# A change to a kernel

A Trainium2 kernel in raw Bass. Each change is traced through the code before it is run; then its result is given, and at the end why.

## The inputs

From the reference program:

~~~python
D_MODEL = 1024
BATCH = 1
SEQ = 512
DEPTH = 1
CHUNK = 64
N_MEM = 256
EPS = 1e-6
ROPE_THETA = 10000.0
NEG = -1e30
A_HEADS = 4
A_DK = 64
A_DV = 2 * A_DK
A_QK_W = A_HEADS * 2 * A_DK
A_WIDTH = A_HEADS * A_DV
Q_BLOCK = 128
B_HEADS = 8
B_DH = 64
B_WIDTH = B_HEADS * B_DH
B_LEFT_CHUNKS = 8
B_MAX_REL = 256
X_HEADS = 4
X_DH = D_MODEL // X_HEADS
D_FF = -(-(8 * D_MODEL) // (3 * 256)) * 256
OFF_QA = 0
OFF_KA = OFF_QA + A_QK_W
OFF_VA = OFF_KA + A_QK_W
OFF_QB = OFF_VA + A_WIDTH
OFF_KB = OFF_QB + B_WIDTH
OFF_VB = OFF_KB + B_WIDTH
OFF_GA = OFF_VB + B_WIDTH
OFF_GB = OFF_GA + D_MODEL
IN_COLS = OFF_GB + D_MODEL
GRID_W = 64
CTX_LEN = 256
D_HYENA = 512
D_GLA = D_MODEL - D_HYENA
GLA_HEADS = 4
GLA_DK = D_GLA // 2
GLA_DV = D_GLA
GLA_HEAD_DK = GLA_DK // GLA_HEADS
GLA_HEAD_DV = GLA_DV // GLA_HEADS
GATE_RANK = 16
GATE_NORMALIZER = 16.0
GLA_CHUNK = 64
SHORT_CONV = 3
FILTER_EMB = 33
FILTER_BANDS = (FILTER_EMB - 1) // 2
FILTER_HIDDEN = 64
FAST_DECAY_PCT = 0.3
def setup_inputs(seed=0):
    out = dict(first_inputs(seed))
    for name, value in second_inputs(seed + 1).items():
        if name != "x":
            out[name + "_2"] = value
    return out
def setup_inputs(seed=0):
    import zlib
    import numpy as np
    out = dict(_drawn_inputs(seed))
    spreads = {}
    factors = {'lam_k1': 3.595,
     'lam_q2': 3.807,
     'rel_bias': 8.0,
     'norm_cross_g': 8.0,
     'norm_mem_g': 6.595,
     'ctx_2': 3.68,
     'c_ctx_2': 4.791,
     'conv_b_2': 3.777,
     'gk_b_fwd_2': 8.0,
     'gk_w_bwd_2': 3.787,
     'gk_b_bwd_2': 8.0,
     'gla_norm_2': 8.0,
     'norm_ffn_g': 5.65,
     'norm_mlp_2': 3.799}
    for name, (base, spread) in spreads.items():
        noise = np.random.default_rng([zlib.crc32(name.encode()), seed]).standard_normal(out[name].shape)
        drawn = base * np.exp(spread * noise) if base else spread * noise
        out[name] = __import__('jax').numpy.asarray(drawn.astype(out[name].dtype))
    for name, factor in factors.items():
        out[name] = (out[name] * factor).astype(out[name].dtype)
    return out
~~~

## The kernel

This version passes the check below. Parts that the changes do not touch are left out, as marked.

~~~python
import collections
from contextlib import ExitStack
import concourse.bass as bass
import numpy as np
from concourse import mybir
ALU = mybir.AluOpType
ACT = mybir.ActivationFunctionType
AX = mybir.AxisListType
F32 = mybir.dt.float32
F32R = mybir.dt.float32r
P = 128
D = 1024
DT = D // P
S = 512
# ... lines 15 to 67 left out
class Own:
    def __init__(self, eng, sem):
        self.eng, self.sem, self.n = eng, sem, 0
    def mark(self, ins):
        ins.then_inc(self.sem, 1)
        self.n += 1
    def settle(self):
        self.eng.wait_ge(self.sem, self.n)
    def step(self, ins):
        self.mark(ins)
        self.settle()
def build(nc, t, out):
    ctx = ExitStack()
    with ctx:
# ... lines 82 to 97 left out
        hH = place("hH", [P, DT, S], F32R)
        hL = place("hL", [P, DT, S], F32R)
# ... lines 100 to 102 left out
        tmp = [place(f"tmp{i}", [P, S]) for i in range(4)]
        ident = place("ident", [P, P])
        ones = place("ones", [P, P])
        swap = place("swap", [P, P])
# ... lines 107 to 124 left out
        qA = z("qA", 0, [P, 4, S])
        kA = z("kA", 8, [P, 4, S])
# ... lines 127 to 132 left out
        rope = z("rope", 64, [P, 2, S])
# ... lines 134 to 231 left out
        ps = ctx.enter_context(nc.psum_tensor("ps", [P, 8, S], F32))
        def bank(i, n=S, m=P):
            return ps[0:m, i, 0:n]
# ... lines 235 to 251 left out
        stages = [
            Stage("rope", 8, DT, columns(w_in)),
# ... lines 254 to 289 left out
        for s_ in stages:
# ... lines 291 to 296 left out
            elif s_.name == "hyp":
                order += [(st[name], i) for name, i in WEAVE]
            elif s_.name == "ogp":
                order += [(s_, 0), (s_, 1), (st["grp"], 0), (s_, 2), (s_, 3)]
            elif s_.name not in ("ada", "uu", "grp"):
                order += [(s_, i) for i in range(s_.n)]
        U_ = [Unit(s_, i, u) for u, (s_, i) in enumerate(order)]
        at = {(un.stage.name, un.i): un for un in U_}
        outs, in_bank, made = 0, {}, collections.Counter()
        for un in U_:
# ... lines 307 to 320 left out
        unit_done = sem("unit_done")
        bank_free = sem("bank_free")
# ... lines 323 to 332 left out
        rot_done, roped, v_turned, v_kept, sig_done = (
            sem(n) for n in ("rot_done", "roped", "v_turned", "v_kept", "sig_done"))
# ... lines 335 to 342 left out
        y_ok, silu_done, mem_in, own_v, own_a, mod_ok = (
            sem(n) for n in ("y_ok", "silu_done", "mem_in", "own_v", "own_a", "mod_ok"))
        ctx_in, gla_in, filt_in = (sem(n) for n in ("ctx_in", "gla_in", "filt_in"))
        og_h, yc_ok, yc_h = (sem(n) for n in ("og_h", "yc_ok", "yc_h"))
        h_ok, y_high, head_n = sem("h_ok"), sem("y_high"), sem("head_n")
# ... lines 348 to 397 left out
        def _(sp):
            sp.dma_start(ident[:], t["k_square"][0]).then_inc(tok_in, 16)
            sp.dma_start(tok[:], t["x"][0].rearrange("(t p) d -> p t d", p=P)).then_inc(tok_in, 16)
            for k, dst in enumerate((swap, anti)):
# ... lines 402 to 410 left out
            sp.dma_start(rope[:], t["k_rope"].rearrange("a p s -> p a s")).then_inc(tables_in, 16)
# ... lines 412 to 425 left out
            sp.wait_ge(unit_done, first_u("up"))
            sp.dma_start(memtok[:], t["mem"][0].rearrange("(t p) d -> p t d", p=P)).then_inc(mem_in, 16)
            load(at["up", 3].u, at["cq", 3].u)
            sp.wait_ge(bank_free, first_out("cq"))
# ... lines 430 to 448 left out
            pool.wait_ge(rel_out, 16)
            pool.dma_start(hankel[:], bass.AP(bias_dram, MAX_REL - P + 1, [[1, P], [768, B_HEADS], [1, S]])).then_inc(rel_back, 16)
            for un in U_:
                s_, n = un.stage, width(un.stage)
                pool.wait_ge(high_done, un.u + 1)
                pool.tensor_tensor(WL[un.slot][:, 0:s_.kt, 0:n], raw[un.slot][:, 0:s_.kt, 0:n],
                                   WH[un.slot][:, 0:s_.kt, 0:n].bitcast(F32),
                                   ALU.subtract).then_inc(low_done, 1)
        @block.scalar
        def _(act):
            own = Own(act, own_a)
            act.wait_ge(const_in, CONSTS_IN)
            def high(u):
                if u >= len(U_):
                    return
                un = U_[u]
                act.wait_ge(slab_in[un.slot], un.turn * 16 + 16)
                if u >= SLOTS:
                    act.wait_ge(unit_done, u - SLOTS + 1)
                s_, n = un.stage, width(un.stage)
                act.activation(WH[un.slot][:, 0:s_.kt, 0:n], raw[un.slot][:, 0:s_.kt, 0:n],
                               ACT.Copy).then_inc(high_done, 1)
            def follow(name, after=None, lo=0):
                for i in range(lo, st[name].n):
                    high(at[name, i].u + SLOTS)
                    if after:
                        after(at[name, i])
            def prep_tile(n, n0, k, dst, squares):
                act.wait_ge(x_t, n0 + k + 1)
                if k >= 2:
                    act.wait_ge(x_acc, n0 + k - 1)
                act.activation(dst, bank(3 + k % 2, n), ACT.Copy).then_inc(x_c, 1)
                act.wait_ge(x_c, n0 + k + 1)
                act.activation(squares[k % 2][:, 0:n], dst, ACT.Square).then_inc(x_sq, 1)
            def prep(tiles, n0, keep):
                for k in range(DT):
                    prep_tile(tiles * P, n0, k, keep[:, k, :], tmp[2:4])
            def root_table():
                own.step(act.activation(warm[:], ones[:, 0:1], ACT.Sqrt))
            def stat(name, dst, n=S):
                root_table()
                act.wait_ge(stat_v, stat_no[name] + 1)
                act.activation(dst[:, 0:n], tmp[3][:, 0:n], ACT.Sqrt).then_inc(stat_r, 1)
            def squared(un, g=None, second=None):
                name, i = un.stage.name, un.i
                act.wait_ge(bank_free, un.out + 1)
                if i >= 2:
                    act.wait_ge(res[name], i - 1)
                act.activation(tmp[i % 2][:], x[:, i, :], ACT.Square).then_inc(res_sq[name], 1)
                if second:
                    act.activation(tmp[2 + i % 2][:], x[:, i, :], ACT.Square, scale=vcol(second, i)).then_inc(res_sq[name], 1)
                if g:
                    act.activation(hH[:, i, :], x[:, i, :], ACT.Identity, scale=vcol(g, i)).then_inc(res_high[name], 1)
            prep(ST, 0, x)
            act.wait_ge(vec_ok, 1)
            for k in range(DT):
                act.activation(hH[:, k, :], x[:, k, :], ACT.Identity, scale=vcol("norm_mix_g", k)).then_inc(mix_high, 1)
            stat("x", r)
            for u in range(SLOTS):
                high(u)
            for h in range(B_HEADS):
                act.wait_ge(rel_mm, h + 1)
                act.activation(bias_t[:, h, :], bank(5 + h % 2), ACT.Copy, scale=float(B_DH) ** 0.5).then_inc(bias_ok, 1)
            act.activation(cS[:, :, 0], vec[:, VEC_AT["c_2"]:VEC_AT["c_2"] + DT], ACT.Silu).then_inc(silu_c, 1)
# ... lines 513 to 519 stand in the diff
                    act.activation(dst[:, 0:tt, i * P:(i + 1) * P],
                                   bank(5 + (n0 + i) % 2, tt * P).rearrange("p (t c) -> p t c", c=P),
                                   ACT.Copy).then_inc(v_kept, 1)
                return one
            def values(name, dst, n0, tt=ST):
                one = keep_v(dst, n0, tt)
                for i in range(st[name].n):
                    high(at[name, i].u + SLOTS)
                    if i >= 1:
                        one(i - 1)
                one(st[name].n - 1)
            values("va", vA, 0)
            values("vb", vB, 4)
            def exp_ab(g):
                kind, n = item(g)
                nk, k = (n % ST + 1) * P, 2 * (n % 4)
                act.wait_ge(maxed["ab"], g + 1)
                if kind == "a":
                    if n >= 4:
                        act.wait_ge(turned["ab"], g - 3)
                    for c in range(2):
                        ins = act.activation(pA[n % 4][:, c, 0:nk], bank(3 + 2 * (n % 2) + c, nk), ACT.Exp,
                                             bias=tiny[:, k + c:k + c + 1], scale=A_DK ** -0.5,
                                             accum_out=tiny[:, 8 + k + c:9 + k + c])
                else:
                    ins = act.activation(pB[n % 4][:, 0:nk], pB[n % 4][:, 0:nk], ACT.Exp,
                                         bias=tiny[:, k:k + 1], scale=1.0, accum_out=tiny[:, 8 + k:9 + k])
                ins.then_inc(exped["ab"], 1)
            def keep_ab(m):
                kind, n = item(m)
                h, qt = n // ST, n % ST
                act.wait_ge(turned["ab"], m + 1)
                if kind == "a" and h >= 2:
                    act.wait_ge(pv_done["ab"], h - 1)
                if kind == "b" and h >= 1:
                    act.wait_ge(pv_done["ab"], A_HEADS + max(h - 1, 0))
                dst = (attA if kind == "a" else attB)[h % 2]
                act.activation(dst[:, 0:qt + 1, qt * P:(qt + 1) * P],
                               bank(7, (qt + 1) * P).rearrange("p (t c) -> p t c", c=P),
                               ACT.Copy).then_inc(kept["ab"], 1)
            for g in range(STEPS):
                if g < AB:
                    exp_ab(g)
                un, part = half_at(g)
                if part:
                    high(un.u + SLOTS)
                if 0 <= g - 2 < AB:
                    keep_ab(g - 2)
                if g == 37:
                    for h in range(A_HEADS):
                        act.wait_ge(head_v, h + 1)
                        act.activation(tmp[h][:], tmp[h][:], ACT.Sqrt).then_inc(head_r, 1)
                if g == AB:
                    act.wait_ge(maxed["ab"], AB)
                    for k in range(4):
                        act.wait_ge(head_n, k + 1)
                        act.activation(yaH[:, k, :], qA[:, k, :], ACT.Copy).then_inc(y_high, 1)
                if g == AB + 2:
                    for k in range(3):
                        act.wait_ge(out_b, k + 1)
                        act.activation(ybH[:, k, :], qB[:, k, :], ACT.Copy).then_inc(y_high, 1)
            act.wait_ge(out_b, 4)
            act.activation(ybH[:, 3, :], qB[:, 3, :], ACT.Copy).then_inc(y_high, 1)
            def memory_high(k):
                prep_tile(MEM, 8, k, mem_t[k % 2][:], mem_sq)
                act.activation(memH[:, k, :], mem_t[k % 2][:], ACT.Identity, scale=vcol("norm_mem_g", k)).then_inc(mem_high, 1)
            for i in range(2 * DT):
                j = i // 2 + i % 2 * DT
                act.wait_ge(bank_free, at["gate", j].out + 1)
                act.activation(gates[:, j, :], gates[:, j, :], ACT.Sigmoid).then_inc(sig_done, 1)
                high(at["up", i].u + SLOTS)
                if i % 2:
# ... lines 592 to 595 left out
                    act.activation(mgH[:, k, :], tmp[1 + 2 * (k % 2)][:], ACT.Copy).then_inc(mg_high, 1)
            memory_high(DT - 1)
            stat("mem", rm, MEM)
            follow("out", lambda un: squared(un, g="norm_cross_g"))
# ... lines 600 to 602 left out
            follow("mk", lo=SLOTS)
# ... lines 604 to 611 left out
            def keep_c(m):
# ... lines 613 to 616 left out
                act.activation(pcT[h % 2][:, :, qt * P:(qt + 1) * P],
                               bank(7, MEM).rearrange("p (t c) -> p t c", c=P), ACT.Copy).then_inc(kept["c"], 1)
            def high_c(h):
                act.wait_ge(pv_done["c"], h + 1)
                for j, b_ in enumerate((2, 6)):
                    ins = act.activation(oH[:, 2 * h + j, :], bank(b_), ACT.Copy)
# ... lines 623 to 639 left out
            follow("co", context)
            stat("ctx", rc, MEM)
            stat("ffn", r)
            def keep_rows(i):
                if i % 4 == 3:
# ... lines 645 to 647 left out
                    act.wait_ge(unit_done, at["ada", i].u + 1)
                    act.activation(rows[b % 2][:], bank(5, S, 4), ACT.Copy).then_inc(row_kept, 1)
                    act.wait_ge(row_kept, b + 1)
                    act.dma_start(mod_dram[:, b * S:(b + 1) * S], rows[b % 2][:]).then_inc(row_out[b % 2], 16)
            for i in range(2 * FT):
                un = at["gu", i]
                high(un.u + SLOTS)
                if i % 2 == 0:
                    act.wait_ge(bank_free, un.out + 1)
                    act.activation(tmp[i // 2 % 3][:], tmp[i // 2 % 3][:], ACT.Silu).then_inc(silu_done, 1)
                else:
                    act.wait_ge(prod_ok, i // 2 + 1)
                    act.activation(fH[:, i // 2, :], tmp[3][:], ACT.Copy).then_inc(f_high, 1)
# ... lines 661 to 684 left out
            def high_ab(un):
                if un.i % 2:
                    tt = un.i // 2
                    act.wait_ge(ab_done, tt + 1)
                    for j in range(2):
                        ins = act.activation(abH[:, j, tt, :], ab[j][:], ACT.Copy)
# ... lines 691 to 694 left out
            follow("dn1", high_ab)
            follow("dn2", lambda un: squared(un, second="norm_final_g"))
# ... lines 697 to 699 left out
            def modulate(n0, n, shift, dh, tiles=range(DT)):
                for k in tiles:
                    modulate_tile(n0, n, shift, dh, k)
            def keep_spec(un, dst, m=P):
                high(un.u + SLOTS)
                act.activation(dst, bank(un.bank, S, m), ACT.Copy).then_inc(bank_free, 1)
            shift_1 = lambda k: mod[:, k, 0:1]
            root_table()
            act.wait_ge(bank_free, at["dn2", 7].out + 1)
# ... lines 709 to 717 left out
            modulate(0, S, shift_1, hH, (0,))
            for i, some in enumerate(((1, 2), (3, 4), (5, 6), (7,))):
                keep_spec(at["sb", i], spec[:, HT + i, :])
                modulate(0, S, shift_1, hH, some)
            follow("qp")
# ... lines 723 to 731 left out
            def keep_gla_v(i):
                act.wait_ge(v_turned, 16 + i + 1)
                c = slice(i * P, (i + 1) * P)
                act.activation(vG[:, :, c], bank(6).rearrange("p (t c) -> p t c", c=P), ACT.Copy)
                act.activation(vGc[:, :, c], bank(7, MEM).rearrange("p (t c) -> p t c", c=P), ACT.Copy).then_inc(v_kept, 1)
# ... lines 737 to 752 left out
            def keep_kend(g):
                act.wait_ge(kend_mm, g + 1)
                act.activation(kendT[g][:], bank(7).rearrange("p (t c) -> p t c", c=P), ACT.Copy)
                act.activation(kendcT[g][:], bank(2, MEM).rearrange("p (t c) -> p t c", c=P), ACT.Copy).then_inc(kend_kept, 1)
# ... lines 757 to 769 left out
            def high_Y(k):
                act.wait_ge(y_t, k + 1)
                act.activation(YH[:, k, :], tmp[2 * (k % 2)][:], ACT.Copy)
                act.activation(YH[:, HT + k, :], tmp[2 * (k % 2) + 1][:], ACT.Copy).then_inc(y_h, 1)
# ... lines 774 to 792 left out
            for s_ in range(len(FILL) + 1):
# ... lines 794 to 807 left out
                if s_ == 8:
                    act.wait_ge(bank_free, at["ogp", 3].out + 1)
# ... lines 810 to 814 left out
                for tt in range(HT):
                    if TURN_STEP[tt] == s_:
                        act.wait_ge(wt_mm, tt + 1)
                        act.activation(wtH[:, tt, :], bank(5 + tt % 2), ACT.Copy).then_inc(wt_h, 1)
# ... lines 819 to 821 left out
            for k in range(HT):
                act.activation(yH[:, HT + k, :], og[:, k, :], ACT.Copy).then_inc(og_h, 1)
            follow("inv")
            act.wait_ge(x_moved, 16)
            act.dma_start(x[:], x_dram[:]).then_inc(x_moved, 16)
            for c in range(HT):
                act.wait_ge(yc_ok, c + 1)
                act.activation(yH[:, c, :], tmp[2 + c % 2][:], ACT.Copy).then_inc(yc_h, 1)
            root_table()
            follow("wo", squared)
            act.wait_ge(stat_v, stat_no["mlp2"] + 1)
            act.activation(tok_r[:, 0:4], tok_r[:, 0:4], ACT.Sqrt).then_inc(tok_rr, 1)
            modulate(16, S, lambda k: mod[:, 24 + k, 0:1], hH)
# ... lines 835 to 839 left out
            def hidden_high(q):
                def one(un):
                    act.wait_ge(bank_free, un.out + 1)
                    act.activation(mH[q % 2][:, un.i, :], tmp[un.i % 3][:], ACT.Square).then_inc(m_high, 1)
                return one
            for name, q in (("m1_0", 0), ("m1_1", 1), ("m2_0", 0), ("m1_2", 2), ("m2_1", 1), ("m1_3", 3),
# ... lines 846 to 848 left out
                follow(name, hidden_high(q) if name[1] == "1" else last_tile if q == 3 else None)
# ... lines 850 to 855 left out
        def _(pe):
            def prep_tile(src, tiles, n0, k):
                if k >= 2:
                    pe.wait_ge(x_c, n0 + k - 1)
                for i in range(tiles):
                    ins = pe.transpose(ps[:, 3 + k % 2, i * P:(i + 1) * P], src[:, i, k * P:(k + 1) * P], ident[:])
                ins.then_inc(x_t, 1)
            def prep(src, tiles, n0):
                for k in range(DT):
                    prep_tile(src, tiles, n0, k)
# ... lines 866 to 878 left out
            def unit(un, rh, rl, n=S, m=P, extra=None):
                pe.wait_ge(high_done, un.u + 1)
                if un.free:
                    pe.wait_ge(bank_free, un.free)
                for dst, rh_, rl_, n_ in [(bank(un.bank, n, m), rh, rl, n)] + ([extra(un)] if extra else []):
                    k, kt = 0, un.stage.kt
                    for w, a in ((WH, rh_), (WH, rl_), (WL, rh_)):
                        if w is WL:
                            pe.wait_ge(low_done, un.u + 1)
                        for q in range(kt):
                            ins = pe.matmul(dst, w[un.slot][:, q, 0:m], a[:, q, :], start=(k == 0), stop=(k == 3 * kt - 1))
                            k += 1
                ins.then_inc(unit_done, 1)
            def half(un, part, rh, rl):
                if part == 0:
                    pe.wait_ge(low_done, un.u + 1)
                    if un.free:
                        pe.wait_ge(bank_free, un.free)
                for q in range(4 * part, 4 * part + 4):
                    for e, (w, a) in enumerate(((WH, rh), (WH, rl), (WL, rh))):
                        ins = pe.matmul(bank(un.bank), w[un.slot][:, q, :], a[:, q, :], start=(q == 0 and e == 0),
                                        stop=(q == DT - 1 and e == 2))
                if part:
                    ins.then_inc(unit_done, 1)
            def begin(un):
                pe.wait_ge(low_done, un.u + 1)
                if un.free:
                    pe.wait_ge(bank_free, un.free)
            def piece(un, rh, rl, some, c0, kt):
                for c, q in enumerate(some, c0):
                    for e, (w, a) in enumerate(((WH, rh), (WH, rl), (WL, rh))):
                        ins = pe.matmul(bank(un.bank), w[un.slot][:, q, :], a[:, q, :],
                                        start=(c == 0 and e == 0), stop=(c == kt - 1 and e == 2))
                if c == kt - 1:
                    ins.then_inc(unit_done, 1)
            def opening(name, rh, rl, order, ready, group):
                first = [at[name, j] for j in range(group)]
                for un in first:
                    begin(un)
                for c, (value, q) in enumerate(order):
                    if value:
                        pe.wait_ge(ready, value)
                    for un in first:
                        piece(un, rh, rl, [q], c, un.stage.kt)
            def after_opening(name, rh, rl, order, ready, group=1):
                opening(name, rh, rl, order, ready, group)
                units(name, rh, rl, S, group)
            def tiles(n0=0, n=DT):
                return [(n0 + k + 1, k) for k in range(n)]
            def units(name, rh, rl, n=S, lo=0, hi=None):
                for i in range(lo, st[name].n if hi is None else hi):
                    unit(at[name, i], rh, rl, n)
            def turn_final(k):
                pe.wait_ge(fin_h, k + 1)
                if k >= 2:
                    pe.wait_ge(fin_c, k - 1)
                for i in range(ST):
                    ins = pe.transpose(ps[:, 3 + k % 2, i * P:(i + 1) * P], tmp[2 + k % 2][:, i * P:(i + 1) * P], ident[:])
                ins.then_inc(fin_t, 1)
            pe.wait_ge(tok_in, 32)
            prep(tok, ST, 0)
            pe.wait_ge(const_in, CONSTS_IN)
            pe.wait_ge(vec_in, 16 * len(VEC_ROWS))
            pe.transpose(ps[:, 0, 0:VEC_SPLIT], vecload[0:VEC_SPLIT, 0, :], ident[0:VEC_SPLIT, 0:VEC_SPLIT])
            n = VECS - VEC_SPLIT
            pe.transpose(ps[:, 1, 0:n], vecload[0:n, 1, :], ident[0:n, 0:n]).then_inc(vec_t, 1)
            stat("x", x_acc, DT)
            pe.wait_ge(rel_back, 16)
            for h in range(B_HEADS):
                if h >= 2:
                    pe.wait_ge(bias_ok, h - 1)
                for b in range(ST):
                    d = ST - 1 - b
# ... lines 952 to 967 stand in the diff
                    pe.wait_ge(v_kept, c - 1)
                for q in range(tt):
                    ins = pe.transpose(ps[:, 5 + c % 2, q * P:(q + 1) * P], tmp[un.i % 2][:, q * P:(q + 1) * P], ident[:])
                ins.then_inc(v_turned, 1)
            def values(name, rh, rl, c0, n=S):
                last_i = st[name].n
                for i in range(last_i + 1):
                    if i < last_i:
                        unit(at[name, i], rh, rl, n)
                    if i >= 1:
                        turn_v(at[name, i - 1], c0 + i - 1, n // P)
            values("va", hH, hL, 0)
            values("vb", hH, hL, 4)
            def score_ab(g):
                kind, n = item(g)
                h, qt = n // ST, n % ST
                nk = (qt + 1) * P
                q = slice(qt * P, (qt + 1) * P)
                if kind == "a":
                    if n >= 2:
                        pe.wait_ge(exped["ab"], g - 1)
                    for c in range(2):
                        rows = slice(64 * c, 64 * c + 64)
                        ins = pe.matmul(ps[:, 3 + 2 * (n % 2) + c, 0:nk], qA[rows, h, q], kA[rows, h, 0:nk],
                                        start=True, stop=True)
                else:
                    if n < 3:
                        pe.wait_ge(exped["ab"], A_ITEMS)
                    else:
                        pe.wait_ge(maxed["ab"], g - 2)
                    rows = slice(64 * (h % 2), 64 * (h % 2) + 64)
                    ins = pe.matmul(bank(3 + n % 3, nk), qB[rows, h // 2, q], kB[rows, h // 2, 0:nk],
                                    start=True, stop=True)
                ins.then_inc(scored["ab"], 1)
            def turn_ab(m):
                kind, n = item(m)
                pe.wait_ge(normed["ab"], m + 1)
                if m:
                    pe.wait_ge(kept["ab"], m)
                src = pA[n % 4][:, 0, :] if kind == "a" else pB[n % 4][:]
                for b in range(n % ST + 1):
                    ins = pe.transpose(ps[:, 7, b * P:(b + 1) * P], src[:, b * P:(b + 1) * P], ident[:])
                ins.then_inc(turned["ab"], 1)
            def weigh_ab(head):
                pe.wait_ge(kept["ab"], ST * (head + 1))
                if head < A_HEADS:
                    h = head
                    if h:
                        pe.wait_ge(out_a, h)
                    v, c, rows, src = vA, slice(h * P, (h + 1) * P), slice(0, P), attA[h % 2]
                else:
                    h = head - A_HEADS
                    if h == 0:
                        pe.wait_ge(out_a, A_HEADS)
                    elif h % 2 == 0:
                        pe.wait_ge(out_b, h // 2)
                    v, c, rows, src = vB, slice(h * B_DH, (h + 1) * B_DH), slice(64 * (h % 2), 64 * (h % 2) + 64), attB[h % 2]
                for b in range(ST):
                    ins = pe.matmul(ps[rows, 2, b * P:S], v[:, b, c], src[:, b, b * P:S],
                                    start=(b == 0), stop=True, skip_group_check=True)
                ins.then_inc(pv_done["ab"], 1)
            pe.wait_ge(roped, 8)
            pe.wait_ge(bias_ok, B_HEADS + 1)
            pe.wait_ge(bank_free, first_out("qkb"))
            for g in range(STEPS):
                if g == 1:
                    pe.wait_ge(v_kept, 8)
                if g == A_ITEMS:
                    pe.wait_ge(bank_free, at["qkb", 7].out + 1)
# ... lines 1037 to 1047 left out
                if un:
                    half(un, part, hH, hL)
# ... lines 1050 to 1054 left out
            for i in range(2 * DT):
                yh, yl = (ybH, ybL) if i % 2 else (yaH, yaL)
                if i == 0:
                    opening("up", yh, yl, tiles(0, 4), y_ok, 1)
# ... lines 1059 to 1062 left out
                unit(at["up", i], yh, yl)
                if i % 2:
                    prep_tile(memtok, 2, 8, i // 2)
            opening("out", mgH, mgL, tiles(), res["up"], 1)
# ... lines 1067 to 1073 left out
            def score_c(n):
# ... lines 1075 to 1077 left out
                if n % ST == 0:
                    pe.wait_ge(bank_free, at["cq", 2 * h + 1].out + 1)
# ... lines 1080 to 1099 left out
            for i in range(3):
                unit(at["cq", i], hH, hL)
# ... lines 1102 to 1104 left out
            for s_ in range(C_ITEMS + 4):
# ... lines 1106 to 1108 left out
                if un:
                    half(un, part, hH, hL)
# ... lines 1111 to 1131 left out
            for i in range(DT):
# ... lines 1133 to 1135 left out
                else:
                    unit(un, oH, oL)
# ... lines 1138 to 1140 left out
            def ada(i):
# ... lines 1142 to 1150 left out
                ins.then_inc(unit_done, 1)
# ... lines 1152 to 1167 left out
            for i in range(2 * FT):
                if i == 0:
                    opening("gu", hH, hL, tiles(), res["co"], 1)
                    stat("ffn", res["co"], DT)
                else:
                    unit(at["gu", i], hH, hL)
                ada(i)
            pe.wait_ge(res["gu"], 15)
            for i in range(8):
                unit(at["dn0", i], fH[:, 0:8], fL[:, 0:8])
# ... lines 1178 to 1182 left out
            for i in range(8):
                unit(at["dn1", i], fH[:, 8:15], fL[:, 8:15])
# ... lines 1185 to 1191 left out
            for i in range(8):
                unit(at["dn2", i], fH[:, 15:22], fL[:, 15:22])
# ... lines 1194 to 1201 left out
            unit(at["sa", 0], abH[:, 0], abL[:, 0])
# ... lines 1203 to 1211 left out
            opening("qp", hH, hL, tiles(), md_ok, 2)
            units("ogp", hH, hL, S, 0, 2)
            pe.wait_ge(md_ok, 2 * DT)
            def with_context(un):
                m = width(un.stage)
                unit(un, hH, hL, S, m, lambda un: (bank(3 + un.bank, MEM, m), cH, cL, MEM))
            def gate_mm(g):
                if g:
                    pe.wait_ge(g_y, g)
                else:
                    pe.wait_ge(bank_free, at["grp", 0].out + 1)
# ... lines 1223 to 1225 left out
            def turn_gla_v(c):
                pe.wait_ge(bank_free, at["vp", c].out + 1)
# ... lines 1228 to 1236 left out
            for i in range(2):
                unit(at["ogp", 2 + i], hH, hL)
# ... lines 1239 to 1247 left out
            def turn_kend(g):
# ... lines 1249 to 1251 left out
                else:
                    pe.wait_ge(v_kept, 20)
                    pe.wait_ge(bank_free, at["vp", 3].out + 1)
# ... lines 1255 to 1327 left out
            for s_, (un, part) in enumerate(FILL):
# ... lines 1329 to 1343 left out
                if part is None:
                    pe.wait_ge(wt_l, HT)
                    unit(un, wtH, wtL)
                else:
                    half(un, part, hH, hL)
            pe.wait_ge(gh_scaled, G_HEADS)
            after_opening("inv", YH, YL, [(k + 1 if not j else 0, HT * j + k) for k in range(HT) for j in range(2)], y_l, 2)
            pe.wait_ge(bank_free, first_out("wo"))
# ... lines 1352 to 1355 left out
            after_opening("wo", yH, yL, [(k + 1, (k + HT) % DT) for k in range(DT)], y2_ok, 2)
# ... lines 1357 to 1360 left out
            for name, q in (("m1_0", 0), ("m1_1", 1), ("m2_0", 0), ("m1_2", 2), ("m2_1", 1), ("m1_3", 3),
                            ("m2_2", 2), ("m2_3", 3)):
                if name == "m1_0":
                    after_opening(name, hH, hL, tiles(2 * DT), md_ok, 2)
                elif name[1] == "1":
                    units(name, hH, hL)
                elif q < 3:
                    after_opening(name, mH[q % 2], mL[q % 2], tiles(DT * q), res["m1"])
                else:
                    opening(name, mH[1], mL[1], tiles(DT * q), res["m1"], 1)
                    for i in range(1, DT):
                        unit(at[name, i], mH[1], mL[1])
                        turn_final(i - 1)
            turn_final(DT - 1)
            pe.wait_ge(res["m2_3"], DT)
            for tt in range(ST):
                ins = pe.matmul(ps[:, 7, tt:tt + 1], acc[:, tt * P:(tt + 1) * P], ones[:, 0:1], start=True, stop=True,
                                skip_group_check=True)
            ins.then_inc(stat_sum, 1)
        @block.vector
        def _(dve):
            own = Own(dve, own_v)
            def taken(un):
                dve.wait_ge(bank_free, un.out + 1)
            def each(name, one, lo=0, hi=None):
                for i in range(lo, st[name].n if hi is None else hi):
                    one(at[name, i])
            def stat(name, n=S, sum_bank=7):
                dve.wait_ge(stat_sum, stat_no[name] + 1)
                own.step(dve.tensor_scalar(tmp[3][:, 0:n], bank(sum_bank, n), 1.0 / D, EPS, ALU.mult, ALU.add))
                dve.reciprocal(tmp[3][:, 0:n], tmp[3][:, 0:n]).then_inc(stat_v, 1)
            def low(src, g, dh, dl):
                return dve.scalar_tensor_tensor(dl, src, g, dh.bitcast(F32), ALU.mult, ALU.subtract)
            def rest(src, dh, dl):
                return dve.tensor_tensor(dl, src, dh.bitcast(F32), ALU.subtract)
            def prep(tiles, n0):
                n = tiles * P
                own.step(dve.memset(acc[:], 0.0))
                for k in range(DT):
                    dve.wait_ge(x_sq, n0 + k + 1)
                    dve.tensor_tensor(acc[:, 0:n], acc[:, 0:n], tmp[2 + k % 2][:, 0:n], ALU.add).then_inc(x_acc, 1)
                    dve.wait_ge(x_acc, n0 + k + 1)
            def keep_final(k):
                dve.wait_ge(fin_t, k + 1)
                dve.tensor_copy(final[:, :, k * P:(k + 1) * P], bank(3 + k % 2).rearrange("p (t c) -> p t c", c=P)).then_inc(fin_c, 1)
            dve.wait_ge(rel_in, 16)
            dve.tensor_copy(rel_ext[:, REL:768], rel_ext[:, REL - 1:REL].to_broadcast([B_HEADS, 768 - REL])).then_inc(rel_ok, 1)
            prep(ST, 0)
            dve.wait_ge(vec_t, 1)
            own.step(dve.tensor_copy(vec[:, 0:VEC_SPLIT], ps[:, 0, 0:VEC_SPLIT]))
            own.step(dve.tensor_copy(vec[:, VEC_SPLIT:VECS], ps[:, 1, 0:VECS - VEC_SPLIT]))
            dve.tensor_scalar(vcol("subln_g"), vcol("subln_g"), 1.0 - LAM_INIT, None, ALU.mult).then_inc(vec_ok, 1)
            dve.wait_ge(vec_ok, 1)
            stat("x")
            for k in range(DT):
                dve.wait_ge(mix_high, k + 1)
                low(x[:, k, :], vcol("norm_mix_g", k), hH[:, k, :], hL[:, k, :]).then_inc(h_ok, 1)
            dve.wait_ge(h_ok, DT)
            dve.wait_ge(tables_in, 80)
            for c in range(2):
                own.step(dve.tensor_tensor(lam_parts[:, 2 * c, :], lam_parts[:, 2 * c, :], lam_parts[:, 2 * c + 1, :], ALU.mult))
                dve.reduce_sum(lam_s[:, c:c + 1], lam_parts[:, 2 * c, :], AX.X).then_inc(lam_ok, 1)
            dve.wait_ge(lam_exp, 1)
            own.step(dve.tensor_tensor(lam_s[:, 6:7], lam_s[:, 3:4], lam_s[:, 2:3], ALU.subtract))
            own.step(dve.tensor_scalar(lam_s[:, 7:8], lam_s[:, 6:7], -LAM_INIT, None, ALU.add))
# ... lines 1426 to 1444 stand in the diff
                    dve.tensor_tensor(dst(un.i), bank(un.bank, n), rr[:, 0:n], ALU.mult).then_inc(bank_free, 1)
                return one
            def values(name, c0, rr=r, n=S):
                for i in range(st[name].n):
                    un = at[name, i]
                    dve.wait_ge(unit_done, un.u + 1)
                    if i >= 2:
                        dve.wait_ge(v_turned, c0 + i - 1)
                    dve.tensor_tensor(tmp[i % 2][:, 0:n], bank(un.bank, n), rr[:, 0:n], ALU.mult).then_inc(bank_free, 1)
                dve.wait_ge(v_turned, c0 + st[name].n)
            dve.wait_ge(silu_c, 2)
            own.step(dve.tensor_scalar(cR[:, :, 0:2], cS[:], 1.0, None, ALU.mult))
            dve.tensor_tensor(cR[:, :, 2:4], cS[:], cR[:, :, 0:2].bitcast(F32), ALU.subtract).then_inc(cond_ok, 1)
            values("va", 0)
            values("vb", 4)
            qk_tile = times_r(lambda i: (qB if i < 4 else kB)[:, i % 4, :])
            gate_tile = times_r(lambda i: gates[:, i, :])
            def evict_ab(g):
                un, part = half_at(g)
                if part:
                    if un.stage.name == "qkb":
                        qk_tile(un)
                        return
                    if un.i == 0:
                        dve.wait_ge(pv_done["ab"], 3)
                    if un.i == 4:
                        dve.wait_ge(pv_done["ab"], 4)
                    gate_tile(un)
            def max_ab(g):
                kind, n = item(g)
                h, qt = n // ST, n % ST
                nk, k = (qt + 1) * P, 2 * (n % 4)
                dve.wait_ge(scored["ab"], g + 1)
                if kind == "a":
                    both = ps[:, 3 + 2 * (n % 2):5 + 2 * (n % 2), 0:nk]
                    own.step(dve.memset(both[0:CHUNK, :, nk - CHUNK:nk], NEG))
                    own.step(dve.tensor_reduce(tiny[:, k:k + 2], both, AX.X, ALU.max))
                    dve.tensor_scalar(tiny[:, k:k + 2], tiny[:, k:k + 2], -(A_DK ** -0.5), None, ALU.mult).then_inc(maxed["ab"], 1)
                else:
                    if n >= 4:
                        dve.wait_ge(turned["ab"], g - 3)
                    own.step(dve.tensor_tensor_reduce(
                        out=pB[n % 4][:, 0:nk], in0=bank(3 + n % 3, nk), in1=bias_t[:, h, S - nk:S],
                        scale=float(B_DH) ** -0.5, scalar=-3.0e38, op0=ALU.add, op1=ALU.max,
                        accum_out=tiny[:, k:k + 1]))
                    dve.tensor_scalar(tiny[:, k:k + 1], tiny[:, k:k + 1], -1.0, None, ALU.mult).then_inc(maxed["ab"], 1)
            def norm_ab(g):
                kind, n = item(g)
                nk, k = (n % ST + 1) * P, 2 * (n % 4)
                dve.wait_ge(exped["ab"], g + 1)
                if kind == "a":
                    p1, p2 = pA[n % 4][:, 0, 0:nk], pA[n % 4][:, 1, 0:nk]
                    own.step(dve.reciprocal(tiny[:, 8 + k:10 + k], tiny[:, 8 + k:10 + k]))
                    own.step(dve.tensor_scalar(p2, p2, tiny[:, 9 + k:10 + k], lam_s[:, 7:8], ALU.mult, ALU.mult))
                    dve.scalar_tensor_tensor(p1, p1, tiny[:, 8 + k:9 + k], p2, ALU.mult, ALU.add).then_inc(normed["ab"], 1)
                else:
                    own.step(dve.reciprocal(tiny[:, 8 + k:9 + k], tiny[:, 8 + k:9 + k]))
                    p = pB[n % 4][:, 0:nk]
                    dve.tensor_scalar(p, p, tiny[:, 8 + k:9 + k], None, ALU.mult).then_inc(normed["ab"], 1)
            def keep_out(head):
                if head < A_HEADS:
                    dve.wait_ge(pv_done["ab"], head + 1)
                    dve.tensor_copy(qA[:, head, :], bank(2)).then_inc(out_a, 1)
                    dve.wait_ge(out_a, head + 1)
                    dve.tensor_tensor(tmp[head][:], qA[:, head, :], qA[:, head, :], ALU.mult).then_inc(head_sq, 1)
                elif head % 2:
                    dve.wait_ge(pv_done["ab"], head + 1)
                    dve.tensor_copy(qB[:, (head - A_HEADS) // 2, :], bank(2)).then_inc(out_b, 1)
            def y_low(k):
                src, yh, yl = (qA, yaH, yaL) if k < 4 else (qB, ybH, ybL)
# ... lines 1515 to 1517 left out
            for g in range(STEPS):
# ... lines 1519 to 1533 left out
                if 39 <= g < 43:
                    h = g - 39
                    dve.wait_ge(head_r, h + 1)
                    dve.scalar_tensor_tensor(qA[:, h, :], qA[:, h, :], vcol("subln_g"), tmp[h][:], ALU.mult, ALU.mult).then_inc(head_n, 1)
# ... lines 1538 to 1545 left out
            def memory_tile(k):
# ... lines 1547 to 1549 left out
                own.mark(low(m, vcol("norm_mem_g", k), memH[:, k, :], memL[:, k, :]))
# ... lines 1551 to 1553 left out
            for k in range(DT):
                for j in range(2):
                    un = at["up", 2 * k + j]
                    dve.wait_ge(unit_done, un.u + 1)
                    dve.wait_ge(sig_done, 2 * k + j + 1)
                    dve.tensor_tensor(tmp[2 * j][:], bank(un.bank), gates[:, j * DT + k, :], ALU.mult).then_inc(bank_free, 1)
                    taken(un)
# ... lines 1561 to 1569 left out
            def residual(name, scale=None, g=None, squares=True, done=None, second=None, after=None):
                if squares:
                    own.step(dve.memset(acc[:], 0.0))
                def one(un):
                    xm = x[:, un.i, :]
                    dve.wait_ge(unit_done, un.u + 1)
                    if scale is None:
                        dve.tensor_tensor(xm, bank(un.bank), xm, ALU.add).then_inc(bank_free, 1)
                    else:
                        dve.scalar_tensor_tensor(xm, bank(un.bank), scale(un.i), xm, ALU.mult, ALU.add).then_inc(bank_free, 1)
                    taken(un)
# ... lines 1581 to 1585 left out
                    if second:
                        own.mark(dve.tensor_tensor(acc2[:], acc2[:], tmp[2 + un.i % 2][:], ALU.add))
                    ins = dve.tensor_tensor(acc[:], acc[:], tmp[un.i % 2][:], ALU.add)
                    if g:
                        own.mark(ins)
                        dve.wait_ge(res_high[done], un.i + 1)
                        ins = low(xm, vcol(g, un.i), hH[:, un.i, :], hL[:, un.i, :])
# ... lines 1593 to 1646 left out
            for p in range(FT):
                gate_un, up_un = at["gu", 2 * p], at["gu", 2 * p + 1]
                dve.wait_ge(unit_done, gate_un.u + 1)
                dve.tensor_tensor(tmp[p % 3][:], bank(gate_un.bank), r[:], ALU.mult).then_inc(bank_free, 1)
                dve.wait_ge(unit_done, up_un.u + 1)
                dve.tensor_tensor(tmp[3][:], bank(up_un.bank), r[:], ALU.mult).then_inc(bank_free, 1)
                taken(up_un)
# ... lines 1654 to 1671 left out
            def filter_rows(un_i):
                tt = un_i // 2
                if un_i % 2 == 0:
                    dve.wait_ge(filt_in, 16 * 10)
                    dve.wait_ge(f_out, tt + 1)
                    for j in range(2):
                        own.mark(dve.tensor_tensor(hb[j][:], bank((3, 6)[tt % 2] + j), decay[:, tt, :], ALU.mult))
                    own.settle()
# ... lines 1680 to 1706 left out
            for c, (name, m, col) in enumerate((("norm_mix_2", 8, 0), ("norm_mix_2", 8, 1), ("norm_mlp_2", 32, 0))):
                own.mark(dve.scalar_tensor_tensor(gain[:, c, :], mod[:, m:m + DT, col], 1.0,
                                                  vec[:, VEC_AT[name]:VEC_AT[name] + DT], ALU.add, ALU.mult))
            own.settle()
# ... lines 1711 to 1740 left out
            modulate(0, x, bank(6), S, 3, lambda k: mod[:, k, 0:1], hH, hL)
            def copy_unit(name, i, dst, scale=1.0, also=None, m=P):
                un = at[name, i]
                dve.wait_ge(unit_done, un.u + 1)
# ... lines 1745 to 1747 left out
                ins.then_inc(bank_free, 1)
            dve.wait_ge(bank_free, at["sb", 3].out + 1)
            dve.memset(spec[0:1, HT, :], 0.0)
            dve.wait_ge(rr_mm, 2)
            for k in range(DT):
                ins = dve.scalar_tensor_tensor(x[:, k, :], x[:, k, :], vcol("norm_final_g", k), bank(5), ALU.mult, ALU.mult)
                if k < DT - 1:
                    own.mark(ins)
# ... lines 1756 to 1770 left out
            def sums(g):
# ... lines 1772 to 1774 left out
                if g < 2:
                    own.mark(dve.tensor_tensor_scan(a[:, 0:S], reset[:], b[:, 0:S], 0.0, ALU.mult, ALU.add))
                else:
                    own.mark(dve.tensor_tensor_scan(a[:, 0:S][:, ::-1], reset[:], b[:, 0:S][:, ::-1], 0.0, ALU.mult, ALU.add))
# ... lines 1779 to 1826 left out
            def conv(un):
# ... lines 1828 to 1833 left out
                dve.scalar_tensor_tensor(d3[:, :, 0:CHUNK - 1], b3[:, :, 1:CHUNK], w[2], d3[:, :, 0:CHUNK - 1],
                                         ALU.mult, ALU.add).then_inc(bank_free, 1)
                if tile >= 8:
                    taken(un)
# ... lines 1838 to 1882 left out
            def product(k):
# ... lines 1884 to 1886 left out
                dve.wait_ge(unit_done, re_un.u + 1)
# ... lines 1888 to 1891 left out
                own.mark(dve.tensor_tensor(re[:], ur, kr, ALU.mult))
                dve.tensor_tensor(im[:], ur, ks, ALU.mult).then_inc(bank_free, 1)
                taken(re_un)
                dve.wait_ge(unit_done, im_un.u + 1)
                if k == 0:
                    own.mark(dve.tensor_tensor(nyq[:], us[0:1, :], nyq[:], ALU.mult))
                own.mark(dve.tensor_tensor(yb[0][:], us, ks, ALU.mult))
                dve.tensor_tensor(yb[1][:], us, kr, ALU.mult).then_inc(bank_free, 1)
                own.settle()
                taken(im_un)
                own.mark(dve.tensor_tensor(re[:], re[:], yb[0][:], ALU.subtract))
# ... lines 1903 to 1928 left out
            def take(un, dst, m=P):
                dve.wait_ge(unit_done, un.u + 1)
                dve.tensor_copy(dst, bank(un.bank, S, m)).then_inc(bank_free, 1)
# ... lines 1932 to 1959 left out
            modulate(16, x, bank(6), S, 2, lambda k: mod[:, 24 + k, 0:1], hH, hL)
            def hidden(q):
                for i in range(DT):
                    un = at[f"m1_{q}", i]
                    dve.wait_ge(unit_done, un.u + 1)
                    dve.tensor_scalar(tmp[i % 3][:], bank(un.bank), 0.0, None, ALU.max).then_inc(bank_free, 1)
                    taken(un)
# ... lines 1967 to 2047 left out
~~~

## The check

Each version is built for the chip and then run in the instruction-level simulator with its race detector on. The run must end, and the outputs must be finite and agree with the reference within bounds. A version can fail by a data race, a semaphore race, a deadlock, NaN or inf, wrong values, a read of memory that it has not written, or a refusal by the build. The simulator fills memory that was never written with NaN and refuses most reads of bytes that still belong to an earlier tile.

## Change 1, to the kernel above

~~~diff
--- before.py
+++ after.py
@@ -513,7 +513,15 @@
             act.activation(cS[:, :, 1], vec[:, VEC_AT["c_ctx_2"]:VEC_AT["c_ctx_2"] + DT], ACT.Silu).then_inc(silu_c, 1)
             act.wait_ge(lam_ok, 2)
             act.activation(lam_s[:, 2:4], lam_s[:, 0:2], ACT.Exp).then_inc(lam_exp, 1)
-            follow("rope")
+            def swapped(un):
+                act.wait_ge(unit_done, un.u + 1)
+                if un.i >= 2:
+                    act.wait_ge(roped, un.i - 1)
+                for b in range(4):
+                    ins = act.activation(tmp[un.i % 2][32 * (b ^ 1):32 * (b ^ 1) + 32, :],
+                                         ps[32 * b:32 * b + 32, un.bank, :], ACT.Copy)
+                ins.then_inc(rot_done, 1)
+            follow("rope", swapped)
             def keep_v(dst, n0, tt=ST):
                 def one(i):
                     act.wait_ge(v_turned, n0 + i + 1)
@@ -952,16 +960,7 @@
                     ins = pe.matmul(ps[:, 5 + h % 2, b * P:(b + 1) * P], hankel[:, h, d * P:(d + 1) * P],
                                     anti[:], start=(b == 0), stop=True, skip_group_check=True)
                 ins.then_inc(rel_mm, 1)
-            for i in range(9):
-                if i == 0:
-                    opening("rope", hH, hL, tiles(), h_ok, 2)
-                elif 1 < i < 8:
-                    unit(at["rope", i], hH, hL)
-                if i >= 1:
-                    pe.wait_ge(bank_free, i)
-                    if i >= 3:
-                        pe.wait_ge(roped, i - 2)
-                    pe.matmul(bank(3 + (i - 1) % 2), swap[:], tmp[(i - 1) % 2][:], start=True, stop=True).then_inc(rot_done, 1)
+            after_opening("rope", hH, hL, tiles(), h_ok, 2)
             def turn_v(un, c, tt=ST):
                 pe.wait_ge(bank_free, un.out + 1)
                 if c >= 2:
@@ -1426,19 +1425,18 @@
             dve.wait_ge(bias_ok, B_HEADS)
             dve.memset(bias_t[0:CHUNK, :, S - CHUNK:S], NEG * float(B_DH) ** 0.5).then_inc(bias_ok, 1)
             dve.wait_ge(stat_r, 1)
-            for i in range(9):
-                if i < 8:
-                    un = at["rope", i]
-                    dve.wait_ge(unit_done, un.u + 1)
-                    dve.tensor_tensor(tmp[i % 2][:], bank(un.bank), r[:], ALU.mult).then_inc(bank_free, 1)
-                    taken(un)
-                if i >= 1:
-                    k = i - 1
-                    dve.wait_ge(rot_done, k + 1)
-                    own.mark(dve.tensor_tensor(tmp[2][:], bank(3 + k % 2), rope[:, 1, :], ALU.mult))
-                    own.step(dve.tensor_tensor(tmp[3][:], tmp[k % 2][:], rope[:, 0, :], ALU.mult))
-                    dve.tensor_tensor((qA if k < 4 else kA)[:, k % 4, :], tmp[2][:], tmp[3][:], ALU.add).then_inc(roped, 1)
-                    dve.wait_ge(roped, k + 1)
+            for k in range(2):
+                own.mark(dve.tensor_tensor(rope[:, k, :], rope[:, k, :], r[:], ALU.mult))
+            own.settle()
+            for k in range(8):
+                un = at["rope", k]
+                dve.wait_ge(unit_done, un.u + 1)
+                dve.wait_ge(rot_done, k + 1)
+                dve.tensor_tensor(tmp[2][:], bank(un.bank), rope[:, 0, :], ALU.mult).then_inc(bank_free, 1)
+                taken(un)
+                own.step(dve.tensor_tensor(tmp[3][:], tmp[k % 2][:], rope[:, 1, :], ALU.mult))
+                dve.tensor_tensor((qA if k < 4 else kA)[:, k % 4, :], tmp[2][:], tmp[3][:], ALU.add).then_inc(roped, 1)
+                dve.wait_ge(roped, k + 1)
             def times_r(dst, rr=r, n=S):
                 def one(un):
                     dve.wait_ge(unit_done, un.u + 1)
~~~

### Trace

1. The hunks.
- Hunk 1 (ScalarE): `follow("rope")` gains `swapped`. It copies `ps[32b:32b+32, un.bank, :]` to `tmp[i%2]` at quadrant `b^1`, waits on `unit_done` and `roped`, and increments `rot_done`.
- Hunk 2 (TensorE): the 9-trip loop becomes `after_opening("rope", hH, hL, tiles(), h_ok, 2)`. The `swap` matmuls into banks 3/4, their waits on `bank_free` and `roped`, and the TensorE increment of `rot_done` go.
- Hunk 3 (VectorE): `rope[:, 0:2, :]` is multiplied by `r` in place. An 8-trip loop reads `bank(un.bank)` into `tmp[2]`, reads `tmp[k%2]` into `tmp[3]`, and writes `qA`/`kA`. It touches `unit_done`, `rot_done`, `bank_free`, `roped` and `own_v`.

2. Operands. Each copy reads 32 PSUM partitions from 0, 32, 64, 96 and writes 32 SBUF partitions from 32, 0, 96, 64, fp32, 512 columns, one 2 KiB bank. The Trainium skill, "SBUF — State Buffer", states that an operand takes its partitions from dim 0, stepping one row; both slices do so. Whether ScalarE input and output may start in different quadrants the Trainium skill does not say, so this point stays open. The four destinations are disjoint and cover all 128 partitions. Every new VectorE instruction has at most one PSUM input, and all its inputs start at partition 0.

3. TensorE order. `after_opening` runs `opening(name, ..., 2)` and `units(name, rh, rl, S, 2)`, that is units 0 and 1 interleaved, then units 2 to 7: the same units as before. `unit_done` reaches u+1 in order, with u = i for this first stage. The only bank wait left is `pe.wait_ge(bank_free, un.free)`; the lines that set `un.bank` and `un.free` (307 to 320) are left out.

4. Is a bank overwritten while ScalarE still copies it? At trip k VectorE waits `rot_done >= k+1` before the instruction that increments `bank_free` to k+1. `rot_done` sits on the last of four copies, and ScalarE's queue is strict FIFO according to the Trainium skill, "PSUM — Partial Sum Buffer". So `bank_free` = k+1 follows both readers of the bank. The same wait keeps ScalarE's read and VectorE's read of one bank apart. The stage still gives 8 increments of `bank_free`, so the `out` numbering holds.

5. `tmp[0]`/`tmp[1]` within the stage.
- i=0 writes `tmp[0]`, i=1 writes `tmp[1]`, each after `unit_done` only. Before the stage the printed code uses `tmp[2:4]` alone.
- i=2 waits `roped >= 1`; that increment comes from trip 0's add, which follows `own.step` on the read of `tmp[0]`.
- i=5 waits `roped >= 4`, trip 3's read of `tmp[1]`.
- i=7 waits `roped >= 6`, trip 5's read of `tmp[1]`.
Each rewrite has its wait.

6. `tmp[2]`/`tmp[3]`. The write of `tmp[2]` is followed by `taken(un)`, the write of `tmp[3]` by `own.step`, and the add by `dve.wait_ge(roped, k + 1)`. `tmp[3]` was read by ScalarE's Sqrt in `stat("x", r)`, closed by `dve.wait_ge(stat_r, 1)`. That wait also covers the read of `r`, and `dve.wait_ge(tables_in, 80)` covers `rope`. `own.settle()` orders the in-place scaling before its reads.

7. After the stage. VectorE's `values("va", 0)` writes `tmp[0]`, `tmp[1]` after `roped >= 8`, which follows `rot_done >= 8` and all reads. The removed readers of `tmp` were the `swap` matmuls. Banks 3/4 are next written in `score_ab` behind `pe.wait_ge(roped, 8)`, a line that stays. The `swap` load still increments its semaphore.

8. Deadlock? ScalarE's order is now `high(SLOTS)`, `swapped(0)`, `high(1+SLOTS)`, `swapped(1)`, and so on. `high(i+SLOTS)` waits `unit_done >= i+1` and `slab_in`. Unit i needs `high(i)`, issued at trip i−SLOTS, and a `bank_free` value from an earlier trip j, which needs `swapped(j)` with j < i. `swapped(j)` needs unit j and `roped >= j−1`. Every chain from unit i back to another unit leads to a smaller index. The opening needs `high(0)`, `high(1)`, issued before `follow` when SLOTS ≥ 2; `opening` with group 2 already demanded that. ScalarE reaches `follow` after `lam_ok >= 2`, which VectorE gives before its `lam_exp` and `bias_ok` waits; both increments precede `follow` on ScalarE. `silu_c` also precedes it. No cycle appears.

9. Semaphore producers. `rot_done` has one producer, now ScalarE, with 8 increments as before. `bank_free` in this stage comes from VectorE only, each followed by `taken`. `roped` gains a waiter at values 1 to 6 and keeps one producer.

10. Values. Let y be the bank, rows p, tokens s. Before: t = y·r[p,s]; bank 3/4 = swapᵀ·t; out = (swapᵀ·t)·rope1 + t·rope0. After: out = y·(rope0·r) + y[σ(p)]·(rope1·r), with σ exchanging partitions 0–31 with 32–63 and 64–95 with 96–127. Does moving `r` past the exchange alter the result? `r` is a per-token statistic read from `bank(7)` and applied as `[P, S]` to every feature tile, so a row permutation commutes with it provided the rows are equal; the TensorE `stat` body is left out. Table indices agree: `rope[:, 0]` meets the unswapped term, `rope[:, 1]` the swapped term, in both versions. `rope` is scaled once, outside the loop.

11. Is `swap` the permutation σ? With `A_DK = 64`, `score_ab` takes `rows = slice(64 * c, 64 * c + 64)` as one head vector. A half rotation pairs element j with j+32 inside each 64 rows, which is `b ^ 1`. The result is right if `swap` has entries +1 at those pairs and the minus sign lies in `k_rope[1]`. It is wrong if `swap` carries the sign, or pairs neighbouring elements. The lines that build `k_square` and `k_rope` are left out. The printed lines show no mismatch.

12. Other reads of `rope`. It is placed by `z("rope", 64, [P, 2, S])`; the printed lines read it only in this loop and in the scaling before it. The in-place write covers the same bytes during the same span as the old reads, so no new overlap arises. No buffer is added.

13. Weighing. No fault follows from the printed lines. The riskiest new access is ScalarE's read of `ps[:, un.bank, :]`, beside VectorE's read and TensorE's next write of that bank. It is closed by `dve.wait_ge(rot_done, k + 1)` ahead of the `bank_free` increment, and on the SBUF side by `act.wait_ge(roped, un.i - 1)`. Two points stay open. The first met would be a build refusal of the quadrant-shifted copy; the second would be wrong values if the unseen `swap` is a signed or different permutation. Neither is shown, so the version is expected to pass.

Verdict before the run: it passes the check (chance of passing: 77 in 100).

### Result

The version passed the check. It also gave the right result on a Trainium2 chip.

## Why change 1 passed

A near version failed with a data race:

~~~text
PsumBankConflict: PSUM bank conflict (core 0): Activation READ(ps) and the earlier DVE READ(ps) both use PSUM bank 0, partitions 0-31, and nothing orders them: the earlier instruction is DVE instruction #33 and engine Activation is only synchronized with DVE instructions through #27.
Prior Instruction I-12852 : DVE TensorTensor wait:S[unit_done]>=1 out=[dt.float32@tmp2_65_set:[[512, 128], [1, 512]]] in=[dt.float32@ps_set:[[4096, 128], [1, 512]], dt.float32@rope_91_set:[[1024, 128], [1, 512]]] op=AluOpType.mult  update:S[own_v]++1
[cut]
~~~

From that version to this one:

~~~diff
--- before.py
+++ after.py
@@ -1432,9 +1432,8 @@
                 un = at["rope", k]
                 dve.wait_ge(unit_done, un.u + 1)
-                own.mark(dve.tensor_tensor(tmp[2][:], bank(un.bank), rope[:, 0, :], ALU.mult))
                 dve.wait_ge(rot_done, k + 1)
-                dve.tensor_tensor(tmp[3][:], tmp[k % 2][:], rope[:, 1, :], ALU.mult).then_inc(bank_free, 1)
+                dve.tensor_tensor(tmp[2][:], bank(un.bank), rope[:, 0, :], ALU.mult).then_inc(bank_free, 1)
                 taken(un)
-                own.settle()
+                own.step(dve.tensor_tensor(tmp[3][:], tmp[k % 2][:], rope[:, 1, :], ALU.mult))
                 dve.tensor_tensor((qA if k < 4 else kA)[:, k % 4, :], tmp[2][:], tmp[3][:], ALU.add).then_inc(roped, 1)
                 dve.wait_ge(roped, k + 1)
~~~

The change gives each rope unit's PSUM bank a second reader. ScalarE's `swapped` reads `ps[32 * b:32 * b + 32, un.bank, :]`, VectorE reads `bank(un.bank)`, and `unit_done >= un.u + 1` releases both at once.

The Trainium skill, "PSUM — Partial Sum Buffer", states the rule: two engines on one bank and quadrant at the same time raise a collision error, reads against reads included. The message applies the same rule.

The line that keeps it right is `dve.wait_ge(rot_done, k + 1)` ahead of VectorE's bank read. `rot_done` rides on the last of ScalarE's four copies. That read also carries `bank_free`, so TensorE's next write follows both readers. `act.wait_ge(roped, un.i - 1)` guards the reuse of `tmp[un.i % 2]`.

The near version put `own.mark(dve.tensor_tensor(tmp[2][:], bank(un.bank), rope[:, 0, :], ALU.mult))` before the `rot_done` wait. The message's I-12852 is that instruction at k = 0: wait `unit_done>=1`, output `tmp2`, inputs `ps` and `rope`, update `own_v`. The Activation read of bank 0, partitions 0-31, is likely the b = 0 copy of `swapped`; its text is cut. By that skill page such a pair can corrupt both reads on a chip; no chip run of the near version is shown.

The kernel before the change had VectorE as the rope bank's single printed reader.

The trace in hindsight. Step 4 decided it: the `rot_done` wait orders ScalarE's copies before VectorE's read of the bank and before the `bank_free` increment, which is the pair the near version's message names; step 13 ranked it riskiest.

The pass and the chip run settle two open doubts. The build accepts the quadrant-shifted ScalarE copy of step 2, and the `b ^ 1` exchange of step 11 gives the reference values with the existing `k_rope`.

Steps 3 (bank assignment, `un.free`), 8 (`SLOTS`, slab loads), 10 (equal rows of `r`), 11 (`swap`, `k_rope`) and 12 (placement and other readers of `rope`) rested on left-out lines.

To carry over. When a change adds a second engine that reads a PSUM bank released by the same semaphore, check that one reader waits for the other's completion, since two reads of one bank and quadrant also collide. Check as well that the increment freeing the bank follows both readers.
